# A change to a kernel

A Trainium2 kernel in raw Bass. Each change is traced through the code before it is run; then its result is given, and at the end why.

## The inputs

From the reference program:

~~~python
D_MODEL = 1024
BATCH = 1
SEQ = 512
DEPTH = 2
N_MIXERS = 2
N_META = 16
EXPAND = 2
E_POOL = EXPAND * D_MODEL
POOL_WINDOWS = (2, 4, 8, 16)
N_POOL_GROUPS = len(POOL_WINDOWS)
POOL_GROUP_DIM = E_POOL // N_POOL_GROUPS
E_HGRN = EXPAND * D_MODEL
HGRN_HEAD_DIM = 128
N_HGRN_HEADS = E_HGRN // HGRN_HEAD_DIM
CHUNK = 64
PAD_FRONT = (-N_META) % CHUNK
N_POOL_LAYERS = (DEPTH + 1) // 2
N_HGRN_LAYERS = DEPTH // 2
EPS = 1e-6
N_Q_HEADS = 8
N_KV_HEADS = 2
HEAD_DIM = 64
ATTN_WIDTH = N_Q_HEADS * HEAD_DIM
KV_WIDTH = N_KV_HEADS * HEAD_DIM
WINDOW = 128
ATTN_BLOCK = 128
GMLP_GROUPS = 4
GMLP_GROUP_DIM = 128
GMLP_WIDTH = GMLP_GROUPS * GMLP_GROUP_DIM
CHUNK_2 = 128
SPLITS = (ATTN_WIDTH, KV_WIDTH, KV_WIDTH, ATTN_WIDTH,
          GMLP_WIDTH, GMLP_WIDTH, GMLP_WIDTH, D_MODEL, D_MODEL)
IN_WIDTH = sum(SPLITS)
ALPHA = (2 * DEPTH) ** 0.25
BETA = (8 * DEPTH) ** -0.25
LN_EPS = 1e-5
_drawn_inputs = setup_inputs
def setup_inputs(seed=0):
    out = dict(first_inputs(seed))
    for name, value in second_inputs(seed + 1).items():
        if name != "x":
            out[name + "_2"] = value
    return out
def setup_inputs(seed=0):
    import zlib
    import numpy as np
    out = dict(_drawn_inputs(seed))
    spreads = {}
    factors = {'b_in_2': 8.0,
     'attn_sinks_2': 200.0,
     'gmlp_ln_g_2': 53.878,
     'gmlp_ln_b_2': 50.789,
     'w_spatial_2': 3.029,
     'b_spatial_2': 53.983,
     'b_out_2': 2.807,
     'w_branch_attn_2': 4.01}
    for name, (base, spread) in spreads.items():
        noise = np.random.default_rng([zlib.crc32(name.encode()), seed]).standard_normal(out[name].shape)
        drawn = base * np.exp(spread * noise) if base else spread * noise
        out[name] = __import__('jax').numpy.asarray(drawn.astype(out[name].dtype))
    for name, factor in factors.items():
        out[name] = (out[name] * factor).astype(out[name].dtype)
    return out
~~~

## The kernel

This version passes the check below. Parts that the changes do not touch are left out, as marked.

~~~python
from contextlib import ExitStack
import concourse.bass as bass
from concourse import mybir
F32 = mybir.dt.float32
F32R = mybir.dt.float32r
I32 = mybir.dt.int32
ALU = mybir.AluOpType
ACT = mybir.ActivationFunctionType
AX_X = mybir.AxisListType.X
P = 128
D = 1024
KT = D // P
META = 16
SEQ = 512
T = META + SEQ
# ... lines 16 to 21 left out
CH = SEQ // P
LEVELS = 7
# ... lines 24 to 74 left out
PAIR_UNITS = [("f", 0), ("f", 1), ("q", 0), ("q", 1), ("i", 0), ("i", 1), ("g", 0), ("g", 1)]
# ... lines 76 to 90 left out
def program(nc, a, out):
    with ExitStack() as ctx:
        def sb(name, shape, dt=F32, where=ctx):
            return where.enter_context(nc.sbuf_tensor(name, shape, dt))
        def sem(name):
            return ctx.enter_context(nc.semaphore(name))
        acc = [ctx.enter_context(nc.psum_tensor(f"acc{s}", [P, 2, 512], F32)) for s in range(2)]
        aux = ctx.enter_context(nc.psum_tensor("aux", [P, 2, 512], F32))
        aux2 = ctx.enter_context(nc.psum_tensor("aux2", [P, 2, 512], F32))
# ... lines 100 to 116 left out
        ident = sb("ident", [P, P])
# ... lines 118 to 121 left out
        sq = [sqs[:, s, :] for s in range(2)]
        rstd = sb("rstd", [P, T])
        xns = sb("xns", [P, 2, T])
        xn = [xns[:, s, :] for s in range(2)]
# ... lines 126 to 151 left out
        with ExitStack() as in_b:
# ... lines 153 to 179 left out
            kt = [sq[x][:, 0:SEQ - P].rearrange("p (c d) -> p c d", c=CH - 1) for x in range(2)]
            ktm = [sb(f"ktm{x}", [P, P], where=in_b) for x in range(2)]
            st = [sb(f"st{x}", [P, CH, P], where=in_b) for x in range(2)]
            og = [sq[x][:, 0:SEQ] for x in range(2)]
# ... lines 184 to 205 left out
        sb("y_place", [P, PAD_C], where=in_c)
        with ExitStack() as before_g:
            ws = sb("ws", [P, 4, P], where=before_g)
# ... lines 209 to 215 stand in the diff
            qs_a = sb("qs_a", [P, 4, SEQ], F32R, where=made_from)
            za = sb("za", [P, 4, SEQ], where=made_from)
            ug = sb("ug", [P, 4, SEQ], where=made_from)
            zg = sb("zg", [P, 4, SEQ], where=made_from)
        yah = sb("yah", [P, 4, SEQ], F32R, where=in_c)
        yal = sb("yal", [P, 4, SEQ], F32R, where=in_c)
        ygh = sb("ygh", [P, 4, SEQ], F32R, where=in_c)
        ygl = sb("ygl", [P, 4, SEQ], F32R, where=in_c)
        with ExitStack() as before_m:
            kf = sb("kf", [P, SEQ], where=before_m)
            vf = sb("vf", [P, SEQ], where=before_m)
# ... lines 227 to 238 stand in the diff
        junk = sqs[:, :, :].rearrange("p s t -> p (s t)")[:, 0:D]
        def tokens_only(x):
            return x[:, :, :].rearrange("p k t -> p (k t)")[:, META:META + KT * SEQ].rearrange("p (k t) -> p k t", k=KT)
# ... lines 242 to 278 left out
        qs_high, qs_low = sem("qs_high"), sem("qs_low")
        kc_high, kc_low = sem("kc_high"), sem("kc_low")
        vn_step = sem("vn_step")
# ... lines 282 to 288 stand in the diff
        mix_full, yg_step = sem("mix_full"), sem("yg_step")
        yghi_ready, yglo_ready = sem("yghi_ready"), sem("yglo_ready")
        m_ready, mhi_ready, mlo_ready = sem("m_ready"), sem("mhi_ready"), sem("mlo_ready")
        ht_full, bo_full, fnw_landed = sem("ht_full"), sem("bo_full"), sem("fnw_landed")
        hrow_ready = sem("hrow_ready")
        brow_landed, res_ready = sem("brow_landed"), sem("res_ready")
# ... lines 295 to 300 left out
        passed = {"sp": sem("passed_sp"), "pool": sem("passed_pool"), "dve": sem("passed_dve")}
        def wait_apart(eng, name, *waits):
            for s, v in waits:
                eng.wait_ge(s, v)
            eng.sem_inc(passed[name], 1)
# ... lines 306 to 313 left out
        def split_hi(act, kind, m, landed, freed):
# ... lines 315 to 317 left out
            act.activation(piece(whi, kind, m), raw_view(kind, m), ACT.Copy).then_inc(hi_ready, 1)
        def split_lo(dve, kind, m, before):
            dve.wait_ge(hi_ready, before + m + 1)
            dve.tensor_tensor(piece(wlo, kind, m), raw_view(kind, m), piece(whi, kind, m),
                              ALU.subtract).then_inc(lo_ready, 1)
# ... lines 323 to 326 left out
        def unit(pe, slot, kind, m, half, K, rhs, tokens, k_wait=None, mid=None, late=None):
# ... lines 328 to 352 left out
        def weighted_lo(dve, v, k, wcol):
            dve.wait_ge(xhi_ready, 8 * v + k + 1)
            dve.scalar_tensor_tensor(out=xlo[:, k, :], in0=h[:, k, :], scalar=vec1[:, wcol + k:wcol + k + 1],
                                     in1=xhi[:, k, :], op0=ALU.mult, op1=ALU.subtract).then_inc(xlo_ready, 1)
# ... lines 357 to 419 left out
        def first_products(pe, par, x):
            l0 = first_at(par, x)
            both = qall[x][:, l0:l0 + 2, :]
            for c, n in [(c, n) for c in range(CH) for n in range(4)]:
                rows = slice(32 * n, 32 * n + 32)
# ... lines 425 to 428 left out
        def level_products(pe, level, par, x):
# ... lines 430 to 435 left out
            for c, n in [(c, n) for c in range(CH) for n in range(4)] if level <= MASKED else []:
                rows = slice(32 * n, 32 * n + 32)
# ... lines 438 to 509 left out
        def b_vector_step(dve, s, pair, par, z=(zhib, zlob)):
            def scores_read(level, x):
                m = 2 ** (level - 1) if level else None
                src = (aux2 if level % 2 else aux)[:, x, :]
# ... lines 514 to 525 left out
                elif level > MASKED:
                    for n in range(64 // m):
                        rows = slice(2 * m * n, 2 * m * n + m)
# ... lines 529 to 539 left out
            def q_times(level, x):
# ... lines 541 to 544 left out
                blocks = at_level(x, par, m)[1][:, :, 0]
                src, dst = q_of(level, par, x), q_of(level + 1, par, x) if level < LEVELS else q_of(level, par, x)
# ... lines 547 to 569 left out
            elif s == S_KV:
                for x in range(2):
# ... lines 572 to 574 left out
                    dve.tensor_copy(st[x][:, 0, :], aux2[:, x, 0:P]).then_inc(st_ready, 1)
# ... lines 576 to 600 left out
        def b_scalar_step(act, s, pair, par, z=(zhib, zlob)):
            if 1 <= s < GROUPS:
                g = s - 1
                m = 2 ** (2 * g + 1)
                for x in range(2):
                    act.wait_ge(q_step, q_after(pair, 2 * g + 1, x))
                    act.activation(first_halves(q_of(2 * g + 3, par, x), m), first_halves(q_of(2 * g + 2, par, x), m),
                                   ACT.Copy).then_inc(q_copied, 1)
# ... lines 609 to 614 left out
            elif s == S_KT:
                for x in range(2):
                    act.wait_ge(kt_full, 2 * pair + x + 1)
                    act.activation(kt[x][:, :, :], aux[:, x, 0:3 * P].rearrange("p (c d) -> p c d", c=3),
                                   ACT.Copy).then_inc(kt_ready, 1)
                    act.activation(ktm[x][0:META, :], aux[0:META, x, 3 * P:4 * P], ACT.Copy).then_inc(kt_ready, 1)
            elif s == S_O:
                for x in range(2):
                    act.wait_ge(o_full, 2 * pair + x + 1)
                    for c in range(CH):
                        done = act.activation(sq[x][:, P * c:P * c + P], aux[:, x, P * c:P * c + P],
# ... lines 626 to 630 left out
                for x in range(2):
                    for c in range(CH):
                        r = CH * x + c
                        done = act.activation(xn[x][:, P * c:P * c + P], aux[:, x, P * c:P * c + P], ACT.Copy,
                                              scale=om[:, 24 + r:25 + r])
                    done.then_inc(on_ready, 1)
            elif s == S_ON:
                for x in range(2):
                    act.wait_ge(zb_ready, 1 + 2 * pair + x + 1)
                    act.activation(z[0][:, 2 * par + x, :], og[x][:, :], ACT.Copy).then_inc(zbhi_ready, 1)
        def pair_units(i, part):
            if part == "first":
# ... lines 643 to 647 left out
        def pair_half(part, i):
            if part == "first":
                return UB // 2
            if part == "last":
                return U7 // 2
            return UB // 2 + (4 if part == "odd" else 8) + (B_STEPS // 2) * i
# ... lines 654 to 659 stand in the diff
        for entry in C_PLAN:
            stage, index, kind, m, half, u = entry
            if kind == "vg":
# ... lines 663 to 673 left out
        for stage, index, kind, m, half, u in C_PLAN:
# ... lines 675 to 678 left out
        def c_slots():
            att = 0
            order = []
            for entry in C_PLAN:
                stage, index, kind, m, half, u = entry
                for q in range(4 if kind == "vg" else 1):
                    side = []
                    if stage == "za" and index == 0:
                        side.append(("vtc", 0))
                        side.append(("ws", 0))
# ... lines 689 to 695 stand in the diff
                        side.append(("mix", index))
                    order.append((entry, q, side))
            return order
# ... lines 699 to 705 left out
        def load_chunk(sp, n, slot, src, kind, value):
            if not isinstance(value, int) or value > 0:
                wait_apart(sp, "sp", (lo_ready, value))
            w = 256 if kind == "k8" else 512
            sp.dma_start(raw[slot][:, :].rearrange("p (k n) -> p k n", n=w), src)\
# ... lines 711 to 721 left out
        def _(sp):
            def const(dst, src):
                sp.dma_start(dst, src).then_inc(const_landed, 16)
            def x_part(rows, cols, landed):
                sp.dma_start(xt[:, rows.start // P:rows.stop // P, cols],
                             a["x"][0][rows, cols].rearrange("(c p) n -> p c n", p=P)).then_inc(landed, 16)
            def first_chunk(k0, k1, landed):
                sp.dma_start(raw[0][:, 256 * k0:256 * k1].rearrange("p (k n) -> p k n", n=256),
                             w_in_a[:, k0:k1, 0:256]).then_inc(landed, 16)
            x_part(slice(2 * P, SEQ), slice(0, 2 * P), x_landed[0])
            sp.dma_start(ident[:, :], a["c_ident"]).then_inc(first_landed, 16)
# ... lines 733 to 745 left out
            for i in range(A_ITERS):
                n = 0
                for gg in range(2):
# ... lines 749 to 753 left out
                    for kind, src in srcs:
# ... lines 755 to 757 left out
                        if g == 0 and n == 1:
                            sp.wait_ge(x_landed[3], 16)
                        load_chunk(sp, n, n % 2, src, kind, PA + A_PIECES * i + 2 * n - 2 + CREDIT)
                        n += 1
            def load_pair(i, part):
                pair, _, before = pair_units(i, part)
# ... lines 764 to 770 left out
            def values_out(pair):
                sp.wait_ge(vb_ready, 4 * pair + 4)
                if pair:
                    sp.wait_ge(vt_landed, 80 * pair)
                sp.dma_start(v_turn[:, :, :], vb[:, :, :]).then_inc(vb_sent, 16)
            def values_in(pair):
                sp.wait_ge(vb_sent, 16 * pair + 16)
                if pair:
                    sp.wait_ge(o_full, 2 * pair)
# ... lines 780 to 805 left out
            for what, i, part in steps:
                if what == "pair":
# ... lines 808 to 810 left out
                if part == "first":
                    sp.wait_ge(xlo_ready, 16)
                    sp.dma_start(masks[:, :], a["c_masks"]).then_inc(mask_landed, 16)
            for g in (NG - 2, NG - 1):
                for n in range(2):
                    load_and_turn(sp, n, n % 2, w_out_b[:, GT * g:GT * (g + 1), 512 * n:512 * n + 512], "vg",
                                  (PO2 if g == NG - 2 else PO3) + 2 * n - 2 + CREDIT)
            sp.wait_ge(zblo_ready, 4 * NG - 2)
            sp.dma_start(fnw[:, :], a["final_norm_w"].rearrange("(o n) -> o n", o=1).to_broadcast([P, D]))\
              .then_inc(fnw_landed, 16)
            for i in range(DEPTH):
                chunks = []
                for stage, index, kind, m, half, u in C_PLAN:
                    if half or m % 2:
                        continue
                    if kind == "vg":
                        for c in range(2):
                            chunks.append((kind, w_in_c[:, 8 * i + 4 * c:8 * i + 4 * c + 4,
                                                        P * COL2["vg"]:P * COL2["vg"] + 512]))
                    elif kind == "k4":
                        src = w_bra if stage == "bra" else w_brg
                        chunks.append((kind, src[:, 4 * i:4 * i + 4, P * index:P * index + 512]))
                    else:
                        col = P * (COL2[stage] + index)
                        chunks.append((kind, w_in_c[:, 8 * i:8 * i + 8, col:col + 256]))
# ... lines 836 to 842 stand in the diff
                        sp.wait_ge(yglo_ready, 4 * i + 4)
                        sp.dma_start(lng, a["ln_g_2"][i:i + 1, :].to_broadcast([P, D])).then_inc(gb_landed, 16)
                        sp.dma_start(lnb, a["ln_b_2"][i:i + 1, :].to_broadcast([P, D])).then_inc(gb_landed, 16)
                    load_chunk(sp, N, N % 2, src, kind, PC + 2 * N - 2 + CREDIT)
            for c in range(CH - 1):
                sp.wait_ge(x_ready, 4 * DEPTH + c + 1)
                sp.dma_start(out[0][P * c:P * c + P, :], xr[:, c, :]).then_inc(out_sent, 16)
            for half in range(2):
                cols = slice(512 * half, 512 * half + 512)
                sp.wait_ge(x_ready, 4 * DEPTH + CH + half)
                sp.dma_start(out[0][P * (CH - 1):P * CH, cols], xr[:, CH - 1, cols]).then_inc(out_sent, 16)
            sp.wait_ge(out_sent, 16 * (CH + 1))
        @block.gpsimd
        def _(pool):
# ... lines 857 to 860 left out
            for k in range(1, KT):
# ... lines 862 to 864 left out
                pool.tensor_tensor(xn[0], sq[0] if k == 1 else xn[0], sq[k % 2], ALU.add).then_inc(sq_summed, 1)
# ... lines 866 to 870 left out
            with pool.Fori(0, NG) as i:
                for par in range(2):
# ... lines 873 to 882 left out
                    def k_times(level, x):
# ... lines 884 to 886 left out
                        src = k_of(level, par, x)[:, lo:T]
# ... lines 888 to 908 left out
        def _(pe):
# ... lines 910 to 923 left out
            def first_rows():
                pe.wait_ge(first_landed, 32)
                pe.transpose(acc[0][:, 0, NW0:FNW], rows1[NW0:FNW, :], ident[NW0:FNW, NW0:FNW]).then_inc(vec_full, 1)
# ... lines 927 to 931 left out
            def vectors():
                pe.wait_ge(const_landed, 16 * 6)
                pe.wait_ge(rstd_first, 2)
                pe.transpose(aux2[:, 0, 0:N_V1], rows1[:, :], ident[0:N_V1, 0:N_V1]).then_inc(vec_full, 1)
                pe.transpose(aux2[:, 1, 0:N_V2], rows2[:, :], ident[0:N_V2, 0:N_V2]).then_inc(vec_full, 1)
# ... lines 937 to 1046 left out
            def b_pair(i, part, process):
# ... lines 1048 to 1054 left out
                for j, (what, x) in enumerate(PAIR_UNITS):
                    pe.wait_ge(acc_done[x], pair_half(part, i) + j // 2)
                    pe.wait_ge(lo_ready, p0 + j + 1 + CREDIT)
                    first = part == "first" and j == 0
                    unit(pe, x, "k8", j, 0, KT, of_x, T if what in "fi" else SEQ,
                         (lambda k: pe.wait_ge(xlo_ready, KT + k + 1)) if first else None, side,
# ... lines 1061 to 1123 left out
            def turn(b, c):
                pe.wait_ge(x_ready, 4 * b + c + 1)
                pe.wait_ge(xtlo_ready, 4 * b + c)
                dst = aux2
                for k in range(KT):
                    mm = pe.transpose(dst[:, k // 4, P * (k % 4):P * (k % 4) + P],
                                      xr[:, c, P * k:P * k + P], ident[:, :])
# ... lines 1131 to 1143 left out
            for j in range(2):
                g3_part(acc[1], 3, j, (0, 1, 2, 3), True, True)
                if j == 0:
# ... lines 1147 to 1155 stand in the diff
                        for x in range(2):
# ... lines 1157 to 1163 stand in the diff
                    p, b = ATT[s]
                    if s == 0:
                        pe.wait_ge(kc_low, 4 * i + 4)
# ... lines 1167 to 1169 left out
                    pe.wait_ge(asc_ready, 1 + 2 * (base + s))
                    lo = 0 if b else P
                    keys = slice(P * (b - 1) + lo, P * (b + 1))
                    for x in range(2):
                        q = qs[2 * p + x][:, P * b:P * b + P]
# ... lines 1175 to 1190 stand in the diff
                    for c in range(CH):
                        mm = pe.transpose(aux2[:, 0, P * c:P * c + P], vf[:, P * c:P * c + P], ident[:, :])
                    mm.then_inc(vtc_full, 1)
                elif what == "ws":
                    pe.wait_ge(lc_landed, 96 * i + 96)
                    for g in range(4):
                        mm = pe.transpose(aux2[:, 1, P * g:P * g + P], ws[:, g, :], ident[:, :])
                    mm.then_inc(ws_full, 1)
                elif what == "att":
# ... lines 1200 to 1209 left out
            def q_part(i, u, half):
# ... lines 1211 to 1220 left out
                if half == 0 and u == 0:
                    pe.wait_ge(xthi_ready, 4 * i + 2)
                    for k in range(KT):
                        high, _ = of_xc(k, t0, 2 * P)
# ... lines 1225 to 1227 left out
                    for k in range(KT):
                        _, low = of_xc(k, t0, 2 * P)
# ... lines 1230 to 1283 left out
            for i in range(DEPTH):
# ... lines 1285 to 1289 left out
                for (stage, index, kind, m, half, u), q, side in C_ORDER:
                    if stage == "q":
                        continue
# ... lines 1293 to 1306 left out
                    else:
                        k_wait = None
                        if stage in ("bra", "brg"):
                            y, ready = ((yah, yal), yalo_ready) if stage == "bra" else ((ygh, ygl), yglo_ready)
# ... lines 1311 to 1316 left out
                    for what, n in side:
                        side_tensor(i, what, n)
                wo_first(i)
                for c in range(CH):
# ... lines 1321 to 1327 stand in the diff
            act.dma_start(mt[:, :], a["meta_tokens"]).then_inc(meta_landed, 16)
            act.dma_start(raw[0][:, 0:512].rearrange("p (k n) -> p k n", n=256), w_in_a[:, 0:2, 0:256])\
               .then_inc(first_half, 16)
            act.dma_start(xt[:, 0:2, 2 * P:4 * P], a["x"][0][0:2 * P, 2 * P:4 * P].rearrange("(c p) n -> p c n", p=P))\
               .then_inc(x_landed[1], 16)
            def row_squares(half, tiles):
                cols = slice(4 * P * half, 4 * P * half + 4 * P)
                act.wait_ge(x_landed[2 * half + 1], 16 if half else 32)
                for c in tiles:
                    if half and c < 2:
                        act.wait_ge(sx_ready, c + 1)
                    place = xsq[:, c, :] if c < 2 else (xn if half else sq)[c - 2][:, 0:4 * P]
                    act.activation(place, xt[:, c, cols], ACT.Square, accum_out=ss[:, c, half:half + 1])\
                       .then_inc(sx_ready, 1)
            def x_high(k):
                act.wait_ge(xt_turned, k + 1)
                act.activation(xhi[:, k, META:T], x_turned(k), ACT.Copy,
                               scale=vec1[:, NW0 + k:NW0 + k + 1]).then_inc(xhi_ready, 1)
            def half_hi(m):
                act.activation(piece(whi, "k8", m)[:, 0:4, :], raw_view("k8", m)[:, 0:4, :], ACT.Copy)\
                   .then_inc(half_high, 1)
            def rest_hi(m):
                act.activation(piece(whi, "k8", m)[:, 4:KT, :], raw_view("k8", m)[:, 4:KT, :], ACT.Copy)\
# ... lines 1351 to 1357 left out
            act.activation(xhi[:, :, 0:META], meta_w, ACT.Copy).then_inc(meta_high, 1)
# ... lines 1359 to 1381 left out
            act.activation(rstd[:, META:T], aux2[:, 0, :], ACT.Copy).then_inc(rstd_first, 1)
            act.activation(rstd[:, 0:META], aux2[:, 1, 0:META], ACT.Copy).then_inc(rstd_first, 1)
# ... lines 1384 to 1390 left out
            def u_hi(G, n):
                act.wait_ge(win_step, 1 + WIN_AT[G] + (G + 3) * (n + 1))
                act.activation(uhi[:, n, :], pu[n % 2][:, :], ACT.Copy).then_inc(uhi_ready, 1)
            for i in range(A_ITERS):
                for u, (gg, stage, n, kind, m, half) in enumerate(A_PLAN):
# ... lines 1396 to 1405 left out
                    if stage == "grp":
                        act.wait_ge(acc_done[slot], UA // 2 + (A_UNITS // 2) * i + u // 2 + 1)
                        act.activation(zhia[:, n, :], pz[slot][:, :], ACT.Copy).then_inc(zahi_ready, 1)
# ... lines 1409 to 1413 left out
                    if stage == "out" and G == NG - 1:
# ... lines 1415 to 1418 left out
                        act.activation(sq[n % 2][:, :], h[:, n, :], ACT.Square).then_inc(sq_ready, 1)
# ... lines 1420 to 1486 left out
            for s in range(STEPS):
                if s in (1, 2):
                    c = 1 + s
                    act.wait_ge(ht_full, c - 1)
                    act.activation(xr[:, c, :].rearrange("p (j n) -> p j n", j=2), acc[c % 2][:, :, :],
                                   ACT.Copy).then_inc(acc_done[c % 2], 1)
# ... lines 1493 to 1504 left out
            def turned_hi(b, c):
                act.wait_ge(xt_full, 4 * b + c + 1)
                src = aux2
                act.activation(xch[:, :, P * c:P * c + P],
                               src[:, :, :].rearrange("p j (k t) -> p (j k) t", t=P), ACT.Copy)\
# ... lines 1510 to 1513 left out
            def squares(c):
                if c < 2:
                    act.wait_ge(bo_full, c + 1)
                    src, dst = acc[c][:, :, :], junk.rearrange("p (j n) -> p j n", j=2)
                else:
                    act.wait_ge(hrow_ready, c - 1)
                    src, dst = xr[:, c, :], junk
                act.activation(dst, src, ACT.Square, accum_out=lnst[:, c, 12:13]).then_inc(ss_ready, 1)
# ... lines 1522 to 1532 left out
            deviation(0, 3)
            c_split_hi(3)
            turned_hi(0, 2)
# ... lines 1536 to 1565 stand in the diff
                act.wait_ge(lin_done, c_base(i))
                act.dma_start(brow[:, :], a["b_out_2"][i:i + 1, :].to_broadcast([P, D])).then_inc(brow_landed, 16)
                def rows(dst, src):
                    act.dma_start(dst, src).then_inc(lc_landed, 16)
                def row(name, w):
                    return a[name][i:i + 1, :].to_broadcast([P, w])
                rows(ws[:, :, :], a["w_spatial_2"].rearrange("l g t s -> t (l g) s")[:, 4 * i:4 * i + 4, :])
                rows(bvg[:, :], a["b_in_2"][i:i + 1, P * COL2["vg"]:P * COL2["vg"] + 512]
                     .to_broadcast([P, 512]))
                rows(gvg[:, :], row("gmlp_ln_g_2", 512))
                rows(bevg[:, :], row("gmlp_ln_b_2", 512))
                rows(bsp[:, :, :].rearrange("p g t -> p (g t)"),
                     a["b_spatial_2"].rearrange("l g t -> l (g t)")[i:i + 1, :].to_broadcast([P, 512]))
                rows(sinks[:, :], row("attn_sinks_2", 8))
                for (stage, index, kind, m, half, u), q, side in C_ORDER:
# ... lines 1581 to 1586 left out
                    if stage == "q":
# ... lines 1588 to 1592 left out
                        for x in range(2):
                            own = slice(HD * x, HD * x + HD)
                            act.activation(qs[2 * n + x][own, :], qf[n % 2][own, :], ACT.Copy).then_inc(qs_high, 1)
                    elif stage in ("k", "v"):
                        act.activation((kf if stage == "k" else vf)[:, :], psum, ACT.Identity, bias=b)\
                           .then_inc(acc_done[slot], 1)
                        if stage == "k":
                            act.wait_ge(acc_done[slot], c_done(i, u))
                            for kv in range(2):
                                for x in range(2):
                                    act.activation(kch[kv][HD * x:HD * x + HD, :],
                                                   kf[HD * kv:HD * kv + HD, :], ACT.Copy).then_inc(kc_high, 1)
# ... lines 1605 to 1620 left out
                    for what, s in side:
                        if what == "att":
                            att_scalar(i, s, vn_gelu if stage == "vg" and q == 3 else None)
                        elif what == "vtc":
                            act.wait_ge(vtc_full, i + 1)
                            act.activation(vtc[:, :, :], aux2[:, 0, :].rearrange("p (c d) -> p c d", c=CH),
                                           ACT.Copy).then_inc(vtc_ready, 1)
                        elif what == "mix":
                            act.wait_ge(yg_step, 1 + 12 * i + 3 * s + 3)
                            act.activation(ygh[:, s, :], xn[s % 2][:, 0:SEQ], ACT.Copy).then_inc(yghi_ready, 1)
# ... lines 1631 to 1633 left out
                    if stage == "brg":
                        act.wait_ge(m_ready, 8 * i + index + 1)
                        act.activation(mhi[:, index, :], gac[:, n, :], ACT.Copy).then_inc(mhi_ready, 1)
# ... lines 1637 to 1661 left out
        def _(dve):
            for counted in (zb_ready, asc_ready, ya_ready, yg_step, k_ready, win_step,
                            qg_ready, qg_ready):
                dve.sem_inc(counted, 1)
            dve.sem_inc(lo_ready, CREDIT)
# ... lines 1667 to 1676 left out
            def x_low(k):
                dve.wait_ge(xhi_ready, k + 1)
                dve.scalar_tensor_tensor(out=xlo[:, k, META:T], in0=x_turned(k),
                                         scalar=vec1[:, NW0 + k:NW0 + k + 1], in1=xhi[:, k, META:T],
                                         op0=ALU.mult, op1=ALU.subtract).then_inc(xlo_ready, 1)
            def half_lo(m):
                dve.wait_ge(half_high, m + 1)
                dve.tensor_tensor(piece(wlo, "k8", m)[:, 0:4, :], raw_view("k8", m)[:, 0:4, :],
                                  piece(whi, "k8", m)[:, 0:4, :], ALU.subtract).then_inc(half_low, 1)
            def rest_lo(m):
                dve.wait_ge(hi_ready, m + 1)
                dve.tensor_tensor(piece(wlo, "k8", m)[:, 4:KT, :], raw_view("k8", m)[:, 4:KT, :],
                                  piece(whi, "k8", m)[:, 4:KT, :], ALU.subtract).then_inc(lo_ready, 1)
            x_low(0)
            dve.wait_ge(meta_high, 1)
            dve.tensor_tensor(xlo[:, :, 0:META], meta_w, xhi[:, :, 0:META], ALU.subtract).then_inc(meta_high, 1)
# ... lines 1693 to 1726 left out
            def bounds_first():
# ... lines 1728 to 1734 left out
                dve.tensor_tensor(lbt[:, 1, :], l0, lbt[:, 0, :], ALU.subtract).then_inc(lb_step, 1)
                dve.tensor_tensor(lbt[:, 2, :], l1, lbt[:, 0, :], ALU.subtract).then_inc(lb_step, 1)
            def bounds_last():
# ... lines 1738 to 1747 left out
                dve.tensor_tensor(lb[:, :], lbt[:, 2, :], lbt[:, 0, :], ALU.subtract).then_inc(lb_step, 1)
# ... lines 1749 to 1764 left out
            for i in range(A_ITERS):
                for u, (gg, stage, n, kind, m, half) in enumerate(A_PLAN):
# ... lines 1767 to 1770 left out
                    if stage == "v":
# ... lines 1772 to 1788 left out
                        for j in range(G):
                            dve.wait_ge(win_step, 1 + w0 + j + 1)
                            src, dst = spad[j % 2], spad[1 - j % 2]
# ... lines 1792 to 1836 left out
                    if i == 0 and u == 4:
                        dve.wait_ge(vec_full, 3)
                        dve.tensor_copy(vec1[:, FNW:N_V1], aux2[:, 0, FNW:N_V1]).then_inc(vec_ready, 1)
                        dve.tensor_copy(vec2[:, :], aux2[:, 1, 0:N_V2]).then_inc(vec_ready, 1)
# ... lines 1841 to 1844 left out
            def b_pair(i, part, process, after, hold=False):
# ... lines 1846 to 1853 left out
                def finish(j):
                    what, x = PAIR_UNITS[j]
# ... lines 1856 to 1868 left out
                    elif what in "qg":
                        dve.wait_ge(sgb_ready, 6 * pair + (3 if what == "q" else 5) + x)
# ... lines 1871 to 1906 left out
            def split_lo_at(p0, m, kind):
                dve.wait_ge(hi_ready, p0 + m + 1)
                dve.tensor_tensor(piece(wlo, kind, m), raw_view(kind, m), piece(whi, kind, m),
                                  ALU.subtract).then_inc(lo_ready, 1)
# ... lines 1911 to 1957 left out
            def turned_lo(b, c):
                dve.wait_ge(xthi_ready, 4 * b + c + 1)
                src = aux2
                dve.tensor_tensor(xcl[:, :, P * c:P * c + P],
                                  src[:, :, :].rearrange("p j (k t) -> p (j k) t", t=P),
                                  xch[:, :, P * c:P * c + P], ALU.subtract).then_inc(xtlo_ready, 1)
            def h_row(c):
# ... lines 1965 to 1969 left out
                src = aux if c == 2 else acc[1]
                row = xr[:, c, :].rearrange("p (j n) -> p j n", j=2)
                dve.tensor_tensor(row, src[:, :, :], row, ALU.add).then_inc(hrow_ready, 1)
            def root_of(b, c, src, *scale):
                dve.tensor_scalar(lnst[:, c, 14:15], src, *scale).then_inc(ln_ready, 1)
# ... lines 1975 to 2002 left out
            def y_first(i, c):
# ... lines 2004 to 2007 left out
                dve.wait_ge(res_ready, 4 * i + c + 1)
# ... lines 2009 to 2015 left out
            def y_last(i, c):
                row = xr[:, c, 512:1024]
                for n, (src, cols) in enumerate(((aux[:, 1, 0:LAST], slice(0, LAST)),
# ... lines 2019 to 2023 left out
                    dve.tensor_tensor(row[:, cols], src, row[:, cols], ALU.add).then_inc(y1_ready, 1)
# ... lines 2025 to 2028 left out
            def y_second(i, c, held=False):
# ... lines 2030 to 2049 left out
                dve.scalar_tensor_tensor(out=xr[:, c, :], in0=xr[:, c, :], scalar=lnst[:, c, 12:13], in1=lng,
                                         op0=ALU.subtract, op1=ALU.mult).then_inc(xg_ready, 1)
# ... lines 2052 to 2069 left out
            def residual(i, c):
                if c == 0:
                    dve.wait_ge(brow_landed, 16 * i + 16)
                dve.scalar_tensor_tensor(out=xr[:, c, :], in0=xr[:, c, :], scalar=ALPHA, in1=brow[:, :],
                                         op0=ALU.mult, op1=ALU.add).then_inc(res_ready, 1)
            def q_low(i, n):
                for x in range(2):
# ... lines 2077 to 2079 left out
                    dve.tensor_tensor(head[other, :], qf[n % 2][own, :], head[own, :], ALU.subtract)\
                       .then_inc(qs_low, 1)
            def k_low(i):
                dve.wait_ge(kc_high, 4 * i + 4)
                for kv in range(2):
                    own = slice(HD * kv, HD * kv + HD)
                    for x in range(2):
                        dve.tensor_tensor(kcl[kv][HD * x:HD * x + HD, :], kf[own, :], kch[kv][own, :],
                                          ALU.subtract).then_inc(kc_low, 1)
            def att_vector(i, s):
                base = 16 * i
                if 1 <= s < len(ATT) + 1:
                    t = s - 1
                    lo, z = (0 if ATT[t][1] else P), t % 2
                    dve.wait_ge(aexp, 2 * (base + t) + 2)
                    dve.reciprocal(sm[z][:, 2, :], sm[z][:, 1, :]).then_inc(aprob, 1)
                    dve.wait_ge(aprob, 3 * (base + t) + 1)
                    for x in range(2):
                        dve.tensor_scalar(pr[z][:, x, lo:2 * P], pr[z][:, x, lo:2 * P], sm[z][:, 2, x:x + 1], None,
                                          ALU.mult).then_inc(aprob, 1)
                if s < len(ATT):
                    p, b = ATT[s]
# ... lines 2102 to 2105 left out
                    dve.wait_ge(asc_full, base + s + 1)
                    for x in range(2):
                        dve.scalar_tensor_tensor(out=sc[z][:, x, lo:2 * P], in0=nd[:, lo:], scalar=SLOPES[2 * p + x],
                                                 in1=aux[:, x, lo:2 * P],
                                                 op0=ALU.mult, op1=ALU.add).then_inc(asc_ready, 1)
# ... lines 2111 to 2127 stand in the diff
                dve.wait_ge(mix_full, 4 * i + g + 1)
                dve.tensor_tensor(y.rearrange("p (c t) -> p c t", c=CH),
                                  aux[:, 1, :].rearrange("p (c t) -> p c t", c=CH),
# ... lines 2131 to 2136 left out
                dve.tensor_tensor(ygl[:, g, :], y, ygh[:, g, :], ALU.subtract).then_inc(yglo_ready, 1)
# ... lines 2138 to 2151 left out
            def vg_affine(i, c):
# ... lines 2153 to 2155 left out
                dve.scalar_tensor_tensor(out=v, in0=v, scalar=vgst[:, c, 6:7], in1=gvg[:, :],
                                         op0=ALU.subtract, op1=ALU.mult).then_inc(vgn, 1)
# ... lines 2158 to 2176 left out
                        dve.scalar_tensor_tensor(out=(za if stage == "za" else zg)[:, n, :], in0=psum,
                                                 scalar=vec2[:, NIN2 * i + COL2[stage] + n:NIN2 * i + COL2[stage] + n + 1],
                                                 in1=sgc[slot][:, :], op0=ALU.add, op1=ALU.mult)\
# ... lines 2180 to 2298 left out
~~~

## The check

Each version is built for the chip and then run in the instruction-level simulator with its race detector on. The run must end, and the outputs must be finite and agree with the reference within bounds. A version can fail by a data race, a semaphore race, a deadlock, NaN or inf, wrong values, a read of memory that it has not written, or a refusal by the build. The simulator fills memory that was never written with NaN and refuses most reads of bytes that still belong to an earlier tile.

## Change 1, to the kernel above

~~~diff
--- before.py
+++ after.py
@@ -209,7 +209,7 @@
             qs_b = sb("qs_b", [P, 4, SEQ], F32R, where=before_g)
             with ExitStack() as in_rows:
                 brow = sb("brow", [P, D], where=in_rows)
-            pt_more = [sb(f"pt{s}", [P, 4, P], where=before_g) for s in (2, 3)]
+            pt_more = [sb(f"pt{s}", [P, 4, 4, 32], where=before_g) for s in (2, 3)]
         gac = sb("gac", [P, 4, SEQ], where=in_c)
         ggc = sb("ggc", [P, 4, SEQ], where=in_c)
         with ExitStack() as made_from:
@@ -227,12 +227,13 @@
             vtc = sb("vtc", [P, CH, P], where=before_m)
             sc = [sb(f"sc{s}", [P, 2, 2 * P + 1], where=before_m) for s in range(2)]
             pr = [sb(f"pr{s}", [P, 2, 2 * P + 1], where=before_m) for s in range(2)]
-            pt = [sb(f"pt{s}", [P, 4, P], where=before_m) for s in range(2)] + pt_more
+            pt = [sb(f"pt{s}", [P, 4, 4, 32], where=before_m) for s in range(2)] + pt_more
             sgc = [xn[0][:, 0:SEQ], rstd[:, 0:SEQ]]
         with ExitStack() as after_m:
             mlo = sb("mlo", [P, KT, SEQ], F32R, where=after_m)
         in_c.close()
         qs = [(qs_a, qs_b)[n // 4][:, n % 4, :] for n in range(8)]
+        pb = [rows[:, 0:SEQ].rearrange("p (b n j) -> p b n j", b=4, n=4) for rows in (sq[1], xn[1])]
         qf = [s[:, :, :].rearrange("p x k -> p (x k)")[:, 0:SEQ] for s in sc]
         lng = sqs[:, :, :].rearrange("p s t -> p (s t)")[:, 0:D]
         lnb = xns[:, :, :].rearrange("p s t -> p (s t)")[:, 0:D]
@@ -282,7 +283,8 @@
         vtc_full, vtc_ready = sem("vtc_full"), sem("vtc_ready")
         asc_full, asc_ready, arow = sem("asc_full"), sem("asc_ready"), sem("arow")
         aexp, aprob, sink_ready = sem("aexp"), sem("aprob"), sem("sink_ready")
-        apt_full, apt_ready, ao_full = sem("apt_full"), sem("apt_ready"), sem("ao_full")
+        pb_ready, pb_sent, pt_landed = sem("pb_ready"), sem("pb_sent"), sem("pt_landed")
+        ao_full = sem("ao_full")
         ya_ready, yahi_ready, yalo_ready = sem("ya_ready"), sem("yahi_ready"), sem("yalo_ready")
         vgb_ready, vgg_ready, vgn, vgr_ready = (sem("vgb_ready"), sem("vgg_ready"), sem("vgn"),
                                                 sem("vgr_ready"))
@@ -654,6 +656,8 @@
         def c_base(i):
             return LC + C_STEPS * i
         ATT = [(p, b) for p in range(4) for b in range(CH)]
+        VALUES_AT = {8: 0, 12: 1, 16: 2, 19: 3}
+        p_turn = nc.dram_tensor("p_turn", (len(ATT), P, SEQ), F32).ap()
         STEP_OF = {}
         FREED = {}
         n_steps = 0
@@ -689,7 +693,7 @@
                     elif att < len(ATT) and stage in ("za", "u", "vg", "zg", "ga", "gg"):
                         side.append(("att", att))
                         att += 1
-                    elif att < len(ATT) + 3 and att >= len(ATT):
+                    elif att <= max(VALUES_AT) and att >= len(ATT):
                         side.append(("att", att))
                         att += 1
                     if stage in ("gg",) and index < 4:
@@ -836,7 +840,31 @@
                 for j in range(2):
                     for c in range(2):
                         chunks.append(("vg", w_out_c[:, 8 * i + 4 * c:8 * i + 4 * c + 4, 512 * j:512 * j + 512]))
-                for n, (kind, src) in enumerate(chunks):
+                def probabilities_out(t):
+                    sp.wait_ge(pb_ready, 2 * (16 * i + t) + 2)
+                    sp.dma_start(p_turn[t], pb[t % 2].rearrange("p b n j -> p (b n j)")).then_inc(pb_sent, 16)
+                def probabilities_in(t):
+                    sp.wait_ge(pb_sent, 16 * (16 * i + t) + 16)
+                    if t == 2:
+                        sp.wait_ge(res_ready, 4 * i + 4)
+                    if 16 * i + t >= 4:
+                        sp.wait_ge(ao_full, 16 * i + 4 * (t // 4))
+                    blocks = p_turn[t].rearrange("(a p) n -> p a n", a=4)
+                    for b in range(4):
+                        sp.dma_start(pt[t % 4][32 * b:32 * b + 32, :, :, :].rearrange("p a n j -> p a (n j)"),
+                                     blocks[:, :, P * b:P * b + P]).then_inc(pt_landed, 16)
+                queue = [(2 * n - 12.5, "load", n) for n in range(len(chunks))]
+                queue += [(t + 1.6, "out", t) for t in range(len(ATT))]
+                queue += [(max(t + 2.6, 4 * (t // 4) + 4.3 + 0.1 * (t % 4) if t >= 4 else 0), "in", t)
+                          for t in range(len(ATT))]
+                for _, what, n in sorted(queue):
+                    if what == "out":
+                        probabilities_out(n)
+                        continue
+                    if what == "in":
+                        probabilities_in(n)
+                        continue
+                    kind, src = chunks[n]
                     N = C_PIECES // 2 * i + n
                     if n == len(chunks) - 2:
                         sp.wait_ge(yalo_ready, 4 * i + 4)
@@ -1147,9 +1175,9 @@
                     turn(0, 1)
             def att_tensor(i, s):
                 base = 16 * i
-                for t in range(s - 6, s - 2) if s >= 6 and s % 4 == 2 else ():
+                for t in range(4 * VALUES_AT[s], 4 * VALUES_AT[s] + 4) if s in VALUES_AT else ():
                     p, b = ATT[t]
-                    pe.wait_ge(apt_ready, 1 + base + t + 1)
+                    pe.wait_ge(pt_landed, 64 * (base + t) + 64)
                     if b == 0:
                         pe.wait_ge(ya_ready, 1 + 4 * i + p)
                     for kb_ in range(0 if b else 1, 2):
@@ -1157,7 +1185,7 @@
                             kv = (2 * p + x) // 4
                             mm = pe.matmul(aux2[HD * x:HD * x + HD, 1, P * b:P * b + P],
                                            vtc[:, b - 1 + kb_, HD * kv:HD * kv + HD],
-                                           pt[t % 4][:, 2 * x + kb_, :],
+                                           pt[t % 4][:, :, 2 * x + kb_, :],
                                            start=(kb_ == (0 if b else 1)), stop=(kb_ == 1))
                     mm.then_inc(ao_full, 1)
                 if s < len(ATT):
@@ -1175,16 +1203,6 @@
                         pe.matmul(aux[:, x, lo:2 * P], q, kch[p // 2][:, keys], start=True, stop=False)
                         mm = pe.matmul(aux[:, x, lo:2 * P], q, kcl[p // 2][:, keys], start=False, stop=True)
                     mm.then_inc(asc_full, 1)
-                if 2 <= s < len(ATT) + 2:
-                    t = s - 2
-                    b = ATT[t][1]
-                    pe.wait_ge(aprob, 3 * (base + t) + 3)
-                    pe.wait_ge(apt_ready, 1 + base + t)
-                    for x in range(2):
-                        for kb_ in range(0 if b else 1, 2):
-                            mm = pe.transpose(aux2[:, 0, P * (2 * x + kb_):P * (2 * x + kb_ + 1)],
-                                              pr[t % 2][:, x, P * kb_:P * kb_ + P], ident[:, :])
-                    mm.then_inc(apt_full, 1)
             def side_tensor(i, what, n):
                 if what == "vtc":
                     pe.wait_ge(acc_done[1], c_done(i, 5))
@@ -1321,7 +1339,6 @@
                     wo_second(i, c)
         @block.scalar
         def _(act):
-            act.sem_inc(apt_ready, 1)
             act.sem_inc(on_ready, 1)
             act.dma_start(xt[:, 0:2, 0:2 * P], a["x"][0][0:2 * P, 0:2 * P].rearrange("(c p) n -> p c n", p=P))\
                .then_inc(x_landed[0], 16)
@@ -1536,30 +1553,21 @@
             turned_hi(0, 3)
             def att_scalar(i, s, between=None):
                 base = 16 * i
-                if 2 <= s < len(ATT) + 2:
-                    t = s - 2
-                    z, first = t % 2, (0 if ATT[t][1] else 1)
-                    act.wait_ge(apt_full, base + t + 1)
-                    if t >= 4:
-                        act.wait_ge(ao_full, base + t - 3)
-                    if t == 2:
-                        act.wait_ge(res_ready, 4 * i + 4)
-                    act.activation(pt[t % 4][:, :, :].rearrange("p (x k) q -> p x k q", x=2)[:, :, first:, :],
-                                   aux2[:, 0, :].rearrange("p (x k q) -> p x k q", x=2, k=2)[:, :, first:, :],
-                                   ACT.Copy).then_inc(apt_ready, 1)
                 if between is not None:
                     between()
                 if s < len(ATT):
                     lo, z = (0 if ATT[s][1] else P), s % 2
                     act.wait_ge(arow, base + s + 1)
+                    if base + s >= 2:
+                        act.wait_ge(pb_ready, 2 * (base + s - 1))
                     for x in range(2):
                         act.activation(pr[z][:, x, lo:], sc[z][:, x, lo:], ACT.Exp,
                                        bias=sm[z][:, 0, x:x + 1], accum_out=sm[z][:, 1, x:x + 1])\
                            .then_inc(aexp, 1)
-                if s >= 3 and ATT[s - 3][1] == CH - 1:
-                    p = ATT[s - 3][0]
+                if s in VALUES_AT:
+                    p = VALUES_AT[s]
                     act.wait_ge(ya_ready, 1 + 4 * i + p + 1)
-                    act.activation(yah[:, p, :], sq[p % 2][:, 0:SEQ], ACT.Copy).then_inc(yahi_ready, 1)
+                    act.activation(yah[:, p, :], sq[0][:, 0:SEQ], ACT.Copy).then_inc(yahi_ready, 1)
             for i in range(DEPTH):
                 def bias(col):
                     return vec2[:, NIN2 * i + col:NIN2 * i + col + 1]
@@ -2111,17 +2119,30 @@
                     dve.wait_ge(asc_ready, 1 + 2 * (base + s) + 2)
                     dve.wait_ge(sink_ready, 8 * i + 2 * p + min(b, 1) + 1)
                     dve.tensor_reduce(sm[z][:, 0, :], sc[z][:, :, lo:], AX_X, ALU.max, negate=True).then_inc(arow, 1)
+                if 1 <= s < len(ATT) + 1:
+                    t = s - 1
+                    first, z = (0 if ATT[t][1] else 1), t % 2
+                    dve.wait_ge(aprob, 3 * (base + t) + 3)
+                    if base + t >= 2:
+                        dve.wait_ge(pb_sent, 16 * (base + t - 1))
+                    for x in range(2):
+                        dve.transpose(pb[z][:, :, 2 * x + first:2 * x + 2, :].rearrange("p b k j -> p k b j"),
+                                      pr[z][:, x, P * first:2 * P].rearrange("p (k b j) -> p k b j", b=4, j=32))\
+                           .then_inc(pb_ready, 1)
             def att_gate(i, s):
-                if s >= 3 and ATT[s - 3][1] == CH - 1:
-                    p = ATT[s - 3][0]
-                    dve.wait_ge(ao_full, 16 * i + s - 2)
-                    dve.tensor_tensor(sq[p % 2][:, 0:SEQ], aux2[:, 1, :], za[:, p, :], ALU.mult)\
+                if s in VALUES_AT:
+                    p = VALUES_AT[s]
+                    dve.wait_ge(ao_full, 16 * i + 4 * p + 4)
+                    if 4 * i + p:
+                        dve.wait_ge(yahi_ready, 4 * i + p)
+                        dve.wait_ge(yalo_ready, 4 * i + p)
+                    dve.tensor_tensor(sq[0][:, 0:SEQ], aux2[:, 1, :], za[:, p, :], ALU.mult)\
                        .then_inc(ya_ready, 1)
             def att_vector_out(i, s):
-                if s >= 3 and ATT[s - 3][1] == CH - 1:
-                    p = ATT[s - 3][0]
+                if s in VALUES_AT:
+                    p = VALUES_AT[s]
                     dve.wait_ge(yahi_ready, 4 * i + p + 1)
-                    dve.tensor_tensor(yal[:, p, :], sq[p % 2][:, 0:SEQ], yah[:, p, :], ALU.subtract)\
+                    dve.tensor_tensor(yal[:, p, :], sq[0][:, 0:SEQ], yah[:, p, :], ALU.subtract)\
                        .then_inc(yalo_ready, 1)
             def mix_vector(i, g):
                 y, w0 = xn[g % 2][:, 0:SEQ], 12 * i + 3 * g
~~~

### Trace

1. The diff, hunk by hunk.
   - `pt_more` and `pt` become `[P, 4, 4, 32]`, with the same 2 KiB per partition.
   - `pb` is two new views, over `sq[1]` and `xn[1]`, columns 0:512.
   - `apt_full` and `apt_ready` go; `pb_ready`, `pb_sent` and `pt_landed` come.
   - `VALUES_AT` and the DRAM tensor `p_turn` are new, and the extra `att` slots now run to 19.
   - SP gains `probabilities_out` and `probabilities_in`, merged with the chunk loads through a sorted `queue`.
   - PE does four value products at s = 8, 12, 16 and 19, waiting on `pt_landed`; its transposes of `pr` go.
   - ACT loses the copy into `pt`; Exp gains a `pb_ready` wait.
   - DVE gains `dve.transpose` into `pb`; the gate uses only `sq[0]`, with new waits on `yahi_ready` and `yalo_ready`.

2. Does the index mapping hold? The DVE transpose works on 32×32 blocks, as the Trainium skill's VectorE page states. So `pb[32a+i, b, 2x+k, j]` holds `pr[32a+j, x, 128k+32b+i]`. The load takes row `(a p)`, columns `P*b:P*b+P`, into `pt[32b+i, a, n, j]`. That is query 32a+j against key 32b+i of block n. PE reads `pt[:, :, 2*x+kb_, :]`, with the queries in order (a, j). The mapping is right, and the element count is 128 on both sides.

3. Are unwritten bytes sent when b = 0? Then `first` = 1, so t = 0, 4, 8 and 12 leave n = 0 and 2 of `pb[0]` unwritten, while the DMA out sends all 512 columns. `sq[1]` was filled in columns 0:SEQ by the earlier stage's `act.activation(sq[x][:, P * c:P * c + P], ...)`, so old finite bytes go out. PE starts at `kb_` = 1 for b = 0 and never reads those blocks.

4. Slots of `pr`. Exp at s waits `pb_ready` ≥ 2·(base+s−1). At s = 2 that is 2, meaning both transposes of t = 0, which DVE does in its slot 1. At s = 15 it is 28, through t = 13. DVE's transposes wait `aprob` ≥ 3·(base+t)+3, so normalisation precedes them. The removed PE transposes leave no reader of `pr` behind. This is ordered.

5. Slots of `pt`. For t = 4 to 7, SP waits `ao_full` ≥ 16i+4, which follows the products of t = 0 to 3. In layer 1, t = 0 waits for 16. The `brow` overlap of slots 2 and 3 keeps its guard: t = 2 waits `res_ready`, and t = 3 is later in the queue (keys 4.6 and 5.6). So the overwrite side closes.

6. The gate. At s = 8, PE needs `ya_ready` ≥ 1+4i, and DVE writes `sq[0]` after `ao_full` ≥ 4. At s = 12, DVE waits `yahi_ready` ≥ 1 and `yalo_ready` ≥ 1 before rewriting `sq[0]`. At s = 19, p = 3 waits `ao_full` ≥ 16i+16. Each reuse of the single buffer has its wait.

7. Could `xn[1]`, as `pb[1]`, meet `mix_vector` with g = 1? That writes `xn[g % 2]`. The last send from `pb[1]` is t = 15, covered once the gate at s = 19 has seen `ao_full`. Whether `mix` 1 precedes slot 19 depends on `C_PLAN` and on lines left out. This remains possible and is not counted. The `lng` and `lnb` loads wait `yalo_ready` ≥ 4i+4, which follows every send.

8. The queue order. Load n has key 2n−12.5, out t has t+1.6, in t has at least t+2.6. In 0 and out 1 tie at 2.6, and "in" sorts first. In 4 has 8.3, after the products at slot 8. In 15 has 17.6, before slot 19. The loads wait for `lo_ready` of chunk n−2, whose exact lead is in omitted lines. No cycle appears in the printed lines.

9. What does `pt_landed` count? Each in issues four DMAs, each `.then_inc(pt_landed, 16)`. PE at s = 8 waits 64, 128, 192 and 256 in turn, once per t, starting a product after each. Is in 0 complete before in 1 can issue? In 1 waits only `pb_sent` ≥ 32; t = 2 adds `res_ready`; `ao_full` is not asked of in 1 in layer 0. Nothing on SP waits `pt_landed`. So it rests on the outs between the ins: in 4, 5 and 6 (keys 8.3, 8.4 and 8.6) have none between them, and up to twelve DMAs may be in flight on this one semaphore.
   PE's wait for 320, for t = 4, can then be met with increments from in 5 while part of in 4 has not landed. The Trainium skill's DMA page says that completion is not FIFO per issuing engine, and that with two DMAs in flight on one semaphore the wait for the earlier count can pass early. Sharing the SP queue alone therefore does not put in 4's completion before in 5's. The wait for 256 is sound, since it is the total issued by then (in 4 needs `ao_full` ≥ 4), but the waits for 320 and 384 come before their group's total, each followed by reads of `pt[t % 4]`.

10. Does `pb_sent` have the same shape? Early on, in t's wait closes out t before out t+1, because of the tie order. From t = 4 it does not: out 4 has key 5.6, out 5 has 6.6, out 6 has 7.6, and in 4 comes only at 8.3. Out 5 waits `pb_ready` ≥ 12, satisfied in DVE slot 6, and not `pb_sent`. DVE in slot 7, t = 6, waits `pb_sent` ≥ 80 to rewrite `pb[0]`. Increments of out 5 can help to meet 80 while out 4 is still reading `pb[0]`. SP's in 4 also waits for 80, with out 5 and out 6 possibly in flight. So a second semaphore has intermediate counts that different DMAs can fill.

11. How do the printed waits elsewhere compare? `const_landed` is waited at 16·6, `lc_landed` at 96i+96, and `out_sent` at its total; `x_landed` is a list of separate semaphores. Those counts are whole groups or separate counters, so they do not settle step 9. The new intermediate counts have nothing similar closing them.

12. Weighing. The arithmetic, slots and gate hold. The fault to meet first is the intermediate waits on `pt_landed` and `pb_sent`, with several DMAs outstanding on each, on every layer. The expected report is a semaphore race, with a data race on `pt` or `pb` as its companion. The collision of `mix` with `pb[1]` ranks behind. If the checker orders the completions of one queue, the version may pass.

Verdict before the run: it fails with a semaphore race (chance of passing: 27 in 100).

### Result

The version failed with a semaphore race.

~~~text
SemaphoreRace: DVE (I-17266) waits for semaphore $201 pb_sent >= 80, which can be met by SP (I-410) (incremented it to 80) and also by SP (I-412) (incremented it to 96): on hardware the wait may pass after either.
~~~

## Trying a fix

Step 10 found it: I-410 and I-412 are outs 4 and 5, and DVE's `pb_sent >= 80` guards `pb[0]` for t = 6. Each out must wait for the previous one. Step 9's `pt_landed` slip needs one whole-group count, since `ao_full` holds back the next group.

~~~diff
--- before.py
+++ after.py
@@ -843,4 +843,6 @@
                 def probabilities_out(t):
                     sp.wait_ge(pb_ready, 2 * (16 * i + t) + 2)
+                    if 16 * i + t:
+                        sp.wait_ge(pb_sent, 16 * (16 * i + t))
                     sp.dma_start(p_turn[t], pb[t % 2].rearrange("p b n j -> p (b n j)")).then_inc(pb_sent, 16)
                 def probabilities_in(t):
@@ -1178,5 +1180,5 @@
                 for t in range(4 * VALUES_AT[s], 4 * VALUES_AT[s] + 4) if s in VALUES_AT else ():
                     p, b = ATT[t]
-                    pe.wait_ge(pt_landed, 64 * (base + t) + 64)
+                    pe.wait_ge(pt_landed, 64 * (base + 4 * VALUES_AT[s]) + 256)
                     if b == 0:
                         pe.wait_ge(ya_ready, 1 + 4 * i + p)
~~~

Out 5 now follows the landing of out 4, so an increment beyond any counted value of `pb_sent` comes after the counted ones. PE waits for all sixteen loads of a group, and the next group waits for the `ao_full` of its products. Each new wait looks back to DMAs issued earlier, so no cycle appears. The remaining risk is a hidden second fault, such as `mix_vector` with g = 1 writing `xn[1]` before out 15 is done. Chance of passing: 77 in 100.

The patched version passed the check.

The pass confirms that the two patched hunks together satisfy the check; the patched version was not run on a chip, and neither hunk was run alone. The patch cures the fault and gives up the overlap of consecutive sends out of `pb`. "Each out must wait for the previous one" is too strong: separate counters, in the manner of `x_landed`, could also close it. "Needs one whole-group count" is too strong in the same way: one counter for each of the four slots of `pt` would also do. `mix_vector` got no added wait.

## Why change 1 failed

The deciding rule: an increment that a wait did not count is safe when it is ordered after the wait or after the increments that the wait counted; it races when ordered after neither and it can help to meet the wait in place of a counted one. The Trainium skill's DMA page gives the ground: DMAs in flight on one semaphore can fill its count between them. Before the change this path into `pt` was a PE transpose and an ACT copy, ordered by `apt_full` and `apt_ready`, with no DMA in it. On a chip, `dve.transpose` could have rewritten `pb[0]` while out 4 still read it.

The trace in hindsight. The verdict before the run was right. Step 10 decided it: it names the reported wait, DVE at t = 6 for 80, and out 5 as the DMA whose increments can meet it early. Its "From t = 4 it does not" is too broad: in 6 ties with out 7 at 8.6, in 7 ties with out 8 at 9.6, and each time "in" sorts first, so those two outs again follow the landing of the previous one. In each layer only outs 5, 6, 9, 10, 13 and 14 could be issued with the previous out in flight. Step 12 named `pt_landed` and `pb_sent` together without ranking them; the message names `pb_sent`, whose wait falls in DVE's slot 7, before PE's slot 12.

Step 9's second fault was never reported by a run. The patched version closes it as well, with a wait for 64·4 + 256 = 512 before the second group's products, and in 8 cannot issue before `ao_full` reaches 8.

The failing run settles step 12's doubt: the checker did not order these two completions by their shared queue. Steps 7 and 8 left `C_PLAN` and the lead of the loads open on left-out lines; the patched version meets neither failure in the simulator.

To carry over. When a change adds a stream of DMAs on one semaphore, check for each intermediate wait whether a later DMA on it can be issued before the awaited one has landed; a queue order that forbids it for the first trips may stop doing so later.
